# A change to a kernel

A Trainium2 kernel in Tile. Each change is traced through the code before it is run; then its result is given, and at the end why.

## The inputs

From the reference program:

~~~python
D_MODEL = 1024
BATCH = 1
SEQ = 512
DEPTH = 1
DN_HEADS = 4
DN_HEAD_DIM = 128
DN_WIDTH = DN_HEADS * DN_HEAD_DIM
CONV_WIDTH = 4
CHUNK = 64
SWA_HEADS = 8
SWA_KV_HEADS = 2
SWA_GROUP = SWA_HEADS // SWA_KV_HEADS
SWA_HEAD_DIM = 64
SWA_WIDTH = SWA_HEADS * SWA_HEAD_DIM
SWA_KV_WIDTH = SWA_KV_HEADS * SWA_HEAD_DIM
WINDOW = 128
MIX_WIDTH = DN_WIDTH + SWA_WIDTH
IN_SIZES = (3 * DN_WIDTH, DN_WIDTH, DN_HEADS, DN_HEADS, SWA_WIDTH, SWA_KV_WIDTH, SWA_KV_WIDTH)
IN_COLS = sum(IN_SIZES)
N_EXPERTS = 32
TOP_K = 4
D_FF = D_MODEL
SWIGLU_ALPHA = 1.702
SWIGLU_LIMIT = 7.0
MOE_BLOCK = 128
EPS = 1e-6
NEG = -1e30
kernel_name = 'hybrid_deltanet_swa_moe_adaln'
_drawn_inputs = setup_inputs
def setup_inputs(seed: int = 0) -> dict:
    key = jax.random.key(seed)
    ks = jax.random.split(key, 24)
    L = DEPTH
    def nrm(k, shape, scale):
        return jax.random.normal(k, shape, jnp.float32) * scale
    dt = jnp.exp(jax.random.uniform(ks[8], (L, DN_HEADS), jnp.float32,
                                    math.log(1e-3), math.log(1e-1)))
    return {
        'x': nrm(ks[0], (BATCH, SEQ, D_MODEL), 1.0),
        'c': nrm(ks[1], (BATCH, D_MODEL), 1.0),
        'w_ada': nrm(ks[2], (L, D_MODEL, 6 * D_MODEL), 0.5 * D_MODEL ** -0.5),
        'b_ada': nrm(ks[3], (L, 6 * D_MODEL), 0.02),
        'norm1_w': 1.0 + nrm(ks[4], (L, D_MODEL), 0.02),
        'w_in': nrm(ks[5], (L, D_MODEL, IN_COLS), D_MODEL ** -0.5),
        'conv_w': nrm(ks[6], (L, CONV_WIDTH, 3 * DN_WIDTH), CONV_WIDTH ** -0.5),
        'a_log': jnp.log(jax.random.uniform(ks[7], (L, DN_HEADS), jnp.float32, 1.0, 16.0)),
        'dt_bias': dt + jnp.log(-jnp.expm1(-dt)),
        'dn_norm_w': 1.0 + nrm(ks[9], (L, DN_HEAD_DIM), 0.02),
        'q_norm_w': 1.0 + nrm(ks[10], (L, SWA_HEAD_DIM), 0.02),
        'k_norm_w': 1.0 + nrm(ks[11], (L, SWA_HEAD_DIM), 0.02),
        'sinks': nrm(ks[12], (L, SWA_HEADS), 1.0),
        'w_out': nrm(ks[13], (L, MIX_WIDTH, D_MODEL), MIX_WIDTH ** -0.5),
        'norm2_w': 1.0 + nrm(ks[14], (L, D_MODEL), 0.02),
        'w_router': nrm(ks[15], (L, D_MODEL, N_EXPERTS), D_MODEL ** -0.5),
        'b_router': nrm(ks[16], (L, N_EXPERTS), 0.01),
        'w_up': nrm(ks[17], (L, N_EXPERTS, D_MODEL, 2 * D_FF), D_MODEL ** -0.5),
        'b_up': nrm(ks[18], (L, N_EXPERTS, 2 * D_FF), 0.01),
        'w_down': nrm(ks[19], (L, N_EXPERTS, D_FF, D_MODEL), D_FF ** -0.5),
        'b_down': nrm(ks[20], (L, N_EXPERTS, D_MODEL), 0.01),
    }
def setup_inputs(seed=0):
    import zlib
    import numpy as np
    out = dict(_drawn_inputs(seed))
    spreads = {}
    factors = {'norm1_w': 5.3,
     'dn_norm_w': 6.733,
     'q_norm_w': 8.0,
     'k_norm_w': 8.0,
     'sinks': 44.136,
     'norm2_w': 11.554,
     'b_router': 21.733,
     'b_up': 48.695,
     'b_down': 177.061}
    for name, (base, spread) in spreads.items():
        noise = np.random.default_rng([zlib.crc32(name.encode()), seed]).standard_normal(out[name].shape)
        drawn = base * np.exp(spread * noise) if base else spread * noise
        out[name] = jnp.asarray(drawn.astype(out[name].dtype))
    for name, factor in factors.items():
        out[name] = (out[name] * factor).astype(out[name].dtype)
    return out
~~~

## The kernel

This version passes the check below. Parts that the changes do not touch are left out, as marked.

~~~python
from collections import defaultdict
from contextlib import ExitStack, nullcontext
import numpy as np
import concourse.bass as bass
import concourse.tile as tile
from concourse import mybir
from concourse._compat import with_exitstack
F32 = mybir.dt.float32
F32R = mybir.dt.float32r
I32 = mybir.dt.int32
U32 = mybir.dt.uint32
AF = mybir.ActivationFunctionType
OP = mybir.AluOpType
# ... lines 14 to 16 left out
P = 128
D = 1024
T = 512
NT = T // P
KT = D // P
NE = 32
# ... lines 23 to 32 left out
SLACK = 0.1
CONV_END = "V"
PR = {"swa": 1, "conv": 5, "cend": 4, "in": 4, "late": 1, "z": 2, "load": 1, "yS": 7, "fin": 3, "rt": 4, "yT": 3, "rec": 1, "oout": 2}
# ... lines 36 to 40 left out
SW = 256
NSTAT = 1
NB = [4] + [7, 5, 5, 4, 4, 4] + [3] * 9 + [2] * 14 + [1] * 2
NBMAX = max(NB)
SEQ = [4, 2, 3, 2, 4, 2, 2, 2, 3, 3, 3, 2, 4, 5, 2, 4, 3, 2, 2, 3, 2, 7, 2, 3, 3, 2, 5, 2, 2, 3, 1, 1]
ORDER = []
for _n in SEQ:
    ORDER.append(next(_r for _r in range(NE) if NB[_r] == _n and _r not in ORDER))
def _bonus(e):
    return np.where(e < NSTAT, 100000 * (NSTAT - e), 0)
LASTING = ("ID", "I64", "IOTA", "JADD64", "CAPR", "PIDX")
def _constants():
# ... lines 53 to 70 left out
    parts += [
        ("LT", p[:, None] < p[None, :]),
        ("IOTA", np.broadcast_to(np.arange(SW)[None, :], (P, SW))),
        ("TOKT", p[:, None] + P * np.arange(NT)[None, :] - T),
# ... lines 75 to 77 left out
        ("ROWT", T + p[:, None]),
# ... lines 79 to 82 left out
        ("CAPR", np.broadcast_to((32 * np.asarray(NB))[None, :], (P, NE))),
# ... lines 84 to 97 left out
class Flow:
# ... lines 99 to 107 left out
    def add(self, prio, gen):
        t = [prio, len(self.tasks), self.now, None, gen]
        self.tasks.append(t)
        self.step(t)
# ... lines 112 to 118 left out
    def start(self, t):
        at = max(t[2], self.free[t[3][0][0]])
        for tag in t[3][2:]:
# ... lines 122 to 124 left out
            if n >= 0:
                at = max(at, sorted(self.back[tag])[n])
        return at
    def run(self):
        while True:
# ... lines 130 to 133 left out
            for t in self.tasks:
# ... lines 135 to 141 left out
                at = self.start(t)
                if at is not None:
                    can.append((at, t))
            else:
                first = min(at for at, _ in can)
                at, t = min((c for c in can if c[0] <= first + SLACK), key=lambda c: (c[1][0], c[0], c[1][1]))
# ... lines 148 to 150 left out
                self.free[eng] = at + cost
                self.now = at + cost + self.LAT[eng]
                t[2] = at if t[3][0] == "D&" else self.now
                self.step(t)
@with_exitstack
def layer_kernel(ctx: ExitStack, tc: tile.TileContext, A, out, probe=None):
    nc = tc.nc
    V, S, G, TE = nc.vector, nc.scalar, nc.gpsimd, nc.tensor
# ... lines 159 to 163 left out
    const = ctx.enter_context(tc.tile_pool(name="const", bufs=1))
# ... lines 165 to 170 left out
    ce = early.enter_context(tc.tile_pool(name="ce", bufs=1, reuse_waits="tile"))
# ... lines 172 to 193 left out
    cst = const.tile([P, NLAST], F32, name="cst")
    cse = ce.tile([P, CST.shape[1] - NLAST], F32, name="cse")
    def C(name, a=0, b=None):
        o, w = COFF[name]
        t, o = (cst, o) if o < NLAST else (cse, o - NLAST)
        return t[:, o + a:o + (w if b is None else b)]
    ident = C("ID")
# ... lines 201 to 207 left out
    for i in range(NT):
# ... lines 209 to 216 left out
    small = ce.tile([P, 48], F32, name="small")
# ... lines 218 to 221 left out
    eps_t = ce.tile([P, 4], F32, name="eps_t")
# ... lines 223 to 225 left out
    TAGS = {"cv": 4, "hu": 3, "act": 3, "aT": 4}
    one = const.tile([P, 1], F32, name="one")
# ... lines 228 to 232 left out
        V.tensor_scalar(in_, in_, scale, eps, op0=OP.mult, op1=OP.add)
        S.activation(out_, in_, AF.Ln)
        S.activation(out_, out_, AF.Exp, scale=-0.5)
        V.tensor_tensor(tmp, out_, out_, op=OP.mult)
        V.scalar_tensor_tensor(tmp, tmp, -0.5, in_, op0=OP.mult, op1=OP.mult)
        V.scalar_tensor_tensor(out_, tmp, 1.5, out_, op0=OP.add, op1=OP.mult)
    cols = ce.tile([P, 83], F32, name="cols")
# ... lines 240 to 244 left out
    state = {}
    def behind(late, early):
        tc.add_manual_dep(late.ins, early.ins.name,
                          mybir.DependencyInfo(mybir.DependencyClass.NoSync, mybir.DependencyReason.DATA), reason="order")
    def high(x_, hi):
        S.copy(hi.bitcast(F32R), x_)
    def low(x_, hi, lo, eng):
        eng.tensor_tensor(lo.bitcast(F32R), x_, hi, op=OP.subtract)
        return hi.bitcast(F32R), lo.bitcast(F32R)
    def split(x_, hi, lo, eng):
        high(x_, hi)
        return low(x_, hi, lo, eng)
# ... lines 257 to 259 left out
    cact = ce.tile([P, 8], F32, name="cact")
    def silu_c():
        S.activation(cact, cols[:, 0:8], AF.Exp, scale=-1.0)
        V.tensor_scalar(cact, cact, 1.0, None, op0=OP.add)
        V.reciprocal(cact, cact)
        V.tensor_tensor(cact, cact, cols[:, 0:8], op=OP.mult)
    rstd = ce.tile([P, 3, NT], F32, name="rstd")
    ss1 = ce.tile([P, 2, NT], F32, name="ss1")
    hT = [wk("h", "hT", 8) for _ in range(KT)]
    for i in range(NT):
# ... lines 270 to 286 left out
    sc1 = ce.tile([P, 2, 8], F32, name="sc1")
    a1 = ce.tile([P, 8], F32, name="a1")
    hht = [big("hh", "hhi", 2).rearrange("p (k t) -> p k t", t=T) for _ in range(2)]
# ... lines 290 to 297 left out
    zt = [big("z", "sw", 2) for _ in range(2)]
    swt = [t[:, :1536].rearrange("p (i n) -> p i n", n=768) for t in zt]
    av = ce.tile([P, NT, 8], F32, name="av")
    wth = [t[:, 776 * j:776 * j + 776] for t in (big("q", "wth", 1), big("oS", "wth", 1)) for j in range(2)]
    wth += [wk("kv", "wth", 2, D)[:, :776] for _ in range(2)] + [wk("x", "wth", 4, D)[:, :776] for _ in range(2)]
# ... lines 303 to 328 left out
    def win_half(t, lo, hf, eng):
        hs = slice(D * hf, D * hf + D)
        h, l = split(t[:, hs], wk("x", "wih", 4, D), lo[:, hs], eng)
# ... lines 332 to 340 left out
    with tc.manual_schedule(engines={nc.vector.engine, nc.scalar.engine, nc.tensor.engine}):
        for k in range(KT + 1):
# ... lines 343 to 364 left out
            if k:
                for i in range(NT):
                    tok_mm(i, k - 1)
                mm3(tg[0:8], [w[:, 0:8] for w in wtok[k - 1]], hx[k - 1], k == 1, k == KT)
    flow = Flow({"a": 2, "d": 3, "s": 2, "o": 1, "cv": 4, "sv": 2, "x": 4, "r": 3, "m": 7, "L0": 1, "L1": 1, "lp": 6, "room": 2, "kv": 2, "sm": 2,
                 "qS": 2, "on": 2})
# ... lines 371 to 376 left out
    gb = ce.tile([P, NT, 2, 4], F32, name="gb")
    ea = ce.tile([P, 4], F32, name="ea")
    xa = ce.tile([P, NT, 4], F32, name="xa")
    mn = ce.tile([P, NT, 4], F32, name="mn")
    be = ce.tile([P, NT, 4], F32, name="be")
    gP = ce.tile([P, 2, 2, 8], F32, name="gP")
    egc = ce.tile([P, 2, 8], F32, name="egc")
    ekd = ce.tile([P, 2, 8], F32, name="ekd")
    dec = ce.tile([P, 2, 2, 8], F32, name="dec")
    def gates():
# ... lines 387 to 391 left out
        for i in range(NT):
# ... lines 393 to 395 left out
        V.tensor_copy(av, tt[:, 0:8 * NT].rearrange("p (i n) -> p i n", n=8))
        flow.give("s")
        yield "V", 0.15
        V.tensor_tensor(xa, av[:, :, 0:4], bc(small[:, None, 4:8], [P, NT, 4]), op=OP.add)
# ... lines 400 to 407 left out
        V.scalar_tensor_tensor(xa, xa, 0.0, mn, op0=OP.max, op1=OP.add)
        V.scalar_tensor_tensor(gb[:, :, 0, :], xa, -1.0, bc(ea[:, None, :], [P, NT, 4]), op0=OP.mult, op1=OP.mult)
        V.tensor_scalar(be, be, 1.0, None, op0=OP.add)
# ... lines 411 to 427 left out
        TE.matmul(pg2[:, 0:16], lhsT=C("UINC"), rhs=gl, start=True, stop=True)
        TE.matmul(pg2[:, 16:32], lhsT=C("USTR"), rhs=gl, start=True, stop=True)
        for hp in range(2):
            TE.matmul(pg2[:, 32 + 16 * hp:48 + 16 * hp], lhsT=bc(C("HPM", hp, hp + 1), [P, P]), rhs=gl, start=True, stop=True)
# ... lines 432 to 447 left out
        V.scalar_tensor_tensor(e, a, 0.0, e, op0=OP.min, op1=OP.subtract)
        yield "S", ts(T)
        S.activation(e, e, AF.Exp)
    def win(c0):
# ... lines 452 to 454 left out
        lo, ws = None, []
        for hf in range(2):
# ... lines 457 to 462 left out
            if lo is None:
                lo = slot("wl")
            h, l = low(t[:, hs], h, lo[:, hs], (V, G)[hf])
# ... lines 466 to 526 left out
    g2s = const.tile([P, 256], F32, name="g2s")
# ... lines 528 to 565 left out
    kS = const.tile([P, T], F32, name="kS")
    ssq = ce.tile([P, NT, 10], F32, name="ssq")
    rq = ce.tile([P, NT, 10], F32, name="rq")
    rt = ce.tile([P, NT, 10], F32, name="rt")
# ... lines 570 to 572 left out
        V.tensor_scalar(in_, in_, scale, eps, op0=OP.mult, op1=OP.add)
# ... lines 574 to 577 left out
        V.tensor_tensor(tmp, out_, out_, op=OP.mult)
        V.scalar_tensor_tensor(tmp, tmp, -0.5, in_, op0=OP.mult, op1=OP.mult)
        V.scalar_tensor_tensor(out_, tmp, 1.5, out_, op0=OP.add, op1=OP.mult)
    def swa_norms():
        for i in range(NT):
# ... lines 583 to 621 left out
    def swa_weights(i, kv):
        yield [("heads", i), ("late", 5)]
        k0 = 0 if i else P
        w = 256 - k0
# ... lines 626 to 628 left out
        for jj in range(2):
            yield "P", 0.0034 * w, "s"
            pl = bank("s", "ps_l")
            for j in range(2):
                TE.matmul(pl[:, 256 * j + k0:256 * j + 256], lhsT=qS[i][o, 2 * jj + j, :],
                          rhs=kS[o, P * (i - 1) + k0:P * (i + 1)], start=True, stop=True)
            for j in range(2):
                h = 2 * jj + j
                yield "V", tv(w)
                V.scalar_tensor_tensor(L[:, h, k0:], C("RELM", k0, 256), -(2.0 ** -(4 * kv + h + 1)),
                                       pl[:, 256 * j + k0:256 * j + 256], op0=OP.mult, op1=OP.add)
# ... lines 640 to 645 left out
        V.tensor_reduce(mx, L[:, :, k0:], axis=AX.X, op=OP.max)
        V.tensor_tensor(mx, mx, small[:, 8:16][:, hs], op=OP.max)
        V.tensor_scalar(nm, mx, -1.0, None, op0=OP.mult)
        for h in range(4):
            yield "S", ts(w)
            S.activation(L[:, h, k0:], L[:, h, k0:], AF.Exp, bias=nm[:, h:h + 1], accum_out=den[:, h:h + 1])
# ... lines 652 to 656 left out
        V.tensor_tensor(den, den, es, op=OP.add)
        V.reciprocal(den, den)
        for q in range(2):
            hh = slice(2 * q, 2 * q + 2)
            yield "G", tg_(2 * w)
            G.tensor_tensor(L[:, hh, k0:], L[:, hh, k0:], bc(den[:, hh, None], [P, 2, w]), op=OP.mult)
# ... lines 663 to 702 left out
    U64, ST64, I64 = (bc(C(n)[:, None, :], [P, 8, 64]) for n in ("U64", "ST64", "I64"))
    LV = [bc(C(f"LV{i}")[:, None, :], [P, 8, 64]) for i in range(6)]
    Vt, Kg, Kd, aq, Am, XTs = {}, {}, {}, {}, {}, {}
    nrm = ce.tile([P, 6, 2, 8], F32, name="nrm")
# ... lines 707 to 738 left out
        V.tensor_scalar(rqp, rqp, EPS, float(P), op0=OP.add, op1=OP.mult)
        flow.give("d")
        flow.mark("rq", p)
    def decay(p):
# ... lines 743 to 750 left out
        TE.matmul(pD, lhsT=C("USTR"), rhs=flat(Gm), start=True, stop=True)
# ... lines 752 to 792 left out
    def turned(p):
# ... lines 794 to 852 left out
        V.tensor_tensor(XT, Am[p], LV[0], op=OP.mult)
        yield "V", tv(M)
        V.tensor_tensor(XT, XT, I64, op=OP.add)
# ... lines 856 to 926 left out
    bcv, wo, y1 = {}, [], [[None, None] for _ in range(NT)]
    g2p = const.tile([P, 512], F32, name="g2p")
    h2d = dram.tile([ROWS, D], F32, name="h2d")
    ted = dram.tile([2 * NE * CAP, 1], F32, name="ted")
    sums = const.tile([P, 2, NT, NE], F32, name="sums")
    gsa, ohs = sums[:, 0], sums[:, 1]
    oha = kS.rearrange("p (i k e) -> p i k e", k=TOPK, e=NE)
    slots = const.tile([P, NT, 3, TOPK], F32, name="slots")
    ten = const.tile([P, SW], F32, name="ten")
# ... lines 936 to 944 left out
    def loads():
# ... lines 946 to 955 left out
        for i in range(NT):
# ... lines 957 to 1016 left out
    def out_delta(i):
        yield [("wod",), ("yS", i), ("oT", 2 * i + 1)]
        for hf in range(2):
# ... lines 1020 to 1026 left out
            flow.add(PR["rt"] - 1, out_end(i, hf, a))
# ... lines 1028 to 1034 left out
        V.tensor_tensor(yv, yv, tmp, op=OP.add)
# ... lines 1036 to 1038 left out
    def table(i, s0, pay, sels):
# ... lines 1040 to 1043 left out
        for k2 in range(2):
            sel.append(sels[k2]().rearrange("p (k s) -> p k s", k=2))
            for k in (2 * k2, 2 * k2 + 1):
                if s0:
                    V.tensor_scalar(sel[k2][:, k % 2], C("IOTA"), float(s0), slots[:, i, 0, k:k + 1], op0=OP.add, op1=OP.is_equal)
                else:
                    V.tensor_scalar(sel[k2][:, k % 2], C("IOTA"), slots[:, i, 0, k:k + 1], None, op0=OP.is_equal)
# ... lines 1051 to 1055 left out
    def router_bias():
        yield [("wr",), ("s2",)]
        s2c = ce.tile([P, KT], F32, name="s2c")
        state["sb"] = sb = ce.tile([P, NE], F32, name="sb")
        yield "P", 0.9, "s"
        pb = bank("s", "ps_sb")
        for k in range(KT):
            TE.matmul(pb[:, k:k + 1], lhsT=bcv["s2"][:, P * k:P * k + P], rhs=ident[:, 0:1], start=True, stop=True)
        yield "V", 0.15
        V.tensor_copy(s2c, pb[:, 0:KT])
        flow.give("s")
        yield "P", 0.9, "s"
        pb = bank("s", "ps_sb")
        for k in range(KT):
            TE.matmul(pb[:, 0:NE], lhsT=bc(s2c[:, k:k + 1], [P, P]), rhs=state["wr"][:, k, :], start=(k == 0), stop=(k == KT - 1))
        yield "V", 0.15
        V.tensor_tensor(sb, pb[:, 0:NE], small[:, 16:48], op=OP.add)
        flow.give("s")
        flow.mark("bias")
    def second_norm(i, ssb, h2):
        for hf in range(2):
            yield [("y", i, hf)]
            yield "S", ts(T), "s"
            S.activation(bank("s", "junk"), y1[i][hf], AF.Square, accum_out=ssb[:, hf:hf + 1])
            flow.give("s")
        yield "V", 0.12
        V.tensor_tensor(ssb[:, 0:1], ssb[:, 0:1], ssb[:, 1:2], op=OP.add)
        yield from newton(ssb[:, 2:3], ssb[:, 0:1], EPS, 1.0 / D, ssb[:, 3:4])
        flow.mark("rstd", i)
        yield [("h2T", i)]
        for hf in range(2):
            hs = slice(512 * hf, 512 * hf + 512)
            yield "V", tv(T)
            V.scalar_tensor_tensor(h2[:, hs], h2[:, hs], ssb[:, 2:3], bcv["s2"][:, hs], op0=OP.mult, op1=OP.add)
        yield "S", 0.1
        S.dma_start(h2d[P * i:P * i + P], h2)
        flow.give("x")
        see(f"h2_{i}", h2)
        flow.mark("h2", i)
    spare = []
    def rooms():
        yield [("oT", 7)]
        if "room" not in state:
            state["room"] = True
            t = big("z", "room", 2)
            spare.extend([[t[:, 512 * q:512 * q + 512] for q in (0, 1)], [t[:, 512 * q:512 * q + 512] for q in (2, 3)]])
        yield "N", 0.0, "room"
        return spare.pop(0)
    def leave(room):
        spare.append(room)
        flow.give("room")
    def route(i):
        xm = y1[i]
        yield [("y", i, 0), ("wr",), ("a2",)] + [("route", i - 2)] * (i > 1)
        yield "N", 0.0, "cv"
# ... lines 1111 to 1120 stand in the diff
        flow.add(PR["rt"] - 0.2 * i, second_norm(i, ssb, h2))
        room = yield from rooms()
        h2T = []
        for hf in range(2):
            hs = slice(512 * hf, 512 * hf + 512)
            yield [("y", i, hf)]
            yield "V", tv(T)
            V.tensor_tensor(h2[:, hs], xm[hf], bcv["a2"][:, hs], op=OP.mult)
            yield "P", 0.45, "s"
            pt = bank("s", "ps_h2T")
            for k in range(4):
                TE.transpose(pt[:, P * k:P * k + P], h2[:, 512 * hf + P * k:512 * hf + P * k + P], ident)
            yield "S", ts(T)
            t = room[hf]
            S.copy(t, pt)
            flow.give("s")
            h2T.append(t)
        flow.mark("h2T", i)
        wr = state["wr"]
        tag = "od"[i % 2]
        yield "P", 1.0, tag
        pr = bank(tag, "ps_rt")
        lgT, pos, pte = pr[:, 2 * NE:2 * NE + P], pr[:, NE:2 * NE], pr[:, SW:2 * SW]
        lg = pr[:, 0:NE]
        for z in range(2):
            for q in range(4):
                k = 2 * q + z
                TE.matmul(lgT[NE * q:NE * q + NE], lhsT=wr[:, k, :], rhs=h2T[k // 4][:, P * (k % 4):P * (k % 4) + P],
                          start=(z == 0), stop=(z == 1))
        leave(room)
        yield "V", 0.25
        V.tensor_copy(lTs, lgT)
        yield "P", 0.2
        for q in range(2):
            TE.matmul(lg, lhsT=lTs, rhs=C("I64", NE * q, NE * q + NE), start=(q == 0), stop=(q == 1))
        ix = ce.tile([P, 8], U32, name="ix", bufs=2)
        si4 = ce.tile([P, TOPK], I32, name="si4", bufs=2)
        yield [("rstd", i), ("bias",)]
        yield "V", 1.0
        V.scalar_tensor_tensor(lo, lg, ssb[:, 2:3], state["sb"], op0=OP.mult, op1=OP.add)
        V.max(v8, lo)
        V.max_index(ix, v8, lo)
        V.tensor_copy(i4, ix[:, 0:4])
        V.tensor_tensor(oh, bc(C("IOTA")[:, None, 0:NE], k3), bc(i4[:, :, None], k3), op=OP.is_equal)
        V.tensor_reduce(ohs[:, i], oh.rearrange("p k e -> p e k"), axis=AX.X, op=OP.add)
        V.tensor_scalar(g4[:, 4:5], v8[:, 0:1], -1.0, None, op0=OP.mult)
        flow.mark("chosen", i)
        yield "P", 0.2
        for q in range(i):
# ... lines 1170 to 1175 stand in the diff
        V.tensor_tensor(t3, oh, bc(pos[:, None, :], k3), op=OP.mult)
        V.tensor_reduce(slots[:, i, 0], t3, axis=AX.X, op=OP.add)
        V.tensor_copy(si4, slots[:, i, 0])
        V.tensor_scalar(si4, si4, P - 1, None, op0=OP.bitwise_and)
        V.tensor_scalar(slots[:, i, 2], si4, -1.0, C("TOKT", i, i + 1), op0=OP.mult, op1=OP.add)
        room = yield from rooms()
        yield "V", 1.6
        pay, sum_ = table(i, 0, pay, [lambda: room[0], lambda: room[1]])
        sum_(pte)
        leave(room)
        yield "V", 0.5
        V.tensor_reduce(gsa[:, i], pay[:, :, 1].rearrange("p k e -> p e k"), axis=AX.X, op=OP.add)
        if i == 0:
            V.tensor_copy(ten, pte)
        else:
            V.tensor_tensor(ten, ten, pte, op=OP.add)
        flow.mark("ten", i)
        yield [("h2", i)]
        flow.give(tag, "cv")
        flow.mark("route", i)
    stores = []
    def finish(i):
        yield [("route", i), ("bd",), ("g2",)]
        xm = y1[i]
        see(f"gs{i}", gsa[:, i])
        yield "V", 0.3, "sv"
        fin = wk("sv", "fin", 2)
        gs = fin[:, 0:3 * NE].rearrange("p (c e) -> p c e", e=NE)
        V.tensor_copy(gs[:, 0:3:2].bitcast(F32R), bc(gsa[:, i, None], [P, 2, NE]))
        V.tensor_tensor(gs[:, 1].bitcast(F32R), gsa[:, i], gs[:, 0], op=OP.subtract)
        gT = fin[:3 * NE, P:2 * P].bitcast(F32R)
        yield "P", 0.12, "s"
        pg = bank("s", "ps_gT")
        TE.transpose(pg[:3 * NE, 0:P], fin[:, 0:3 * NE], ident)
        yield "S", 0.3
        S.copy(gT, pg[:3 * NE, 0:P])
        flow.give("s")
        for hf in range(2):
            yield "P", 0.25, "s"
            pb = bank("s", "ps_bd")
            TE.matmul(pb, lhsT=gT, rhs=state["bdr"][:, 512 * hf:512 * hf + 512], start=True, stop=True)
            yield "V", tv(T), "cv"
            tmp = wk("cv", "bt", 4)
            V.tensor_tensor(tmp, pb, bcv["g2"][:, 512 * hf:512 * hf + 512], op=OP.mult)
            flow.give("s")
            yv = xm[hf]
            yield ("G", tg_(T)) if i < NT - 1 else ("V", tv(T))
            (G if i < NT - 1 else V).tensor_tensor(yv, yv, tmp, op=OP.add)
            flow.give("cv")
            if i < NT - 1:
                yield "G", 1.0
            stores.append((G if i < NT - 1 else S).dma_start(out[P * i:P * i + P, 512 * hf:512 * hf + 512], yv))
        flow.give("sv")
    def recur():
# ... lines 1230 to 1234 left out
        for n in range(8):
# ... lines 1236 to 1253 left out
            flow.add(PR["oout"], output(n, vn, Sst))
            if n < 7:
                Snew = ml2.tile([P, 4, P], F32, name="Sst")
                yield "P", 0.45, "d", "d"
                pS = [bank("d", "ps_s") for _ in range(2)]
# ... lines 1259 to 1279 left out
        for p in range(2):
            for hp in range(2):
                o = slice(64 * hp, 64 * hp + 64)
                TE.matmul(pA[o, P * p:P * p + P], lhsT=aq[p][o, n, :], rhs=vn[o, p, :], start=True, stop=True)
        pB = pA[:, 2 * P:]
        if n:
            for p in range(2):
                for hp in range(2):
                    TE.matmul(pB[64 * hp:64 * hp + 64, P * p:P * p + P], lhsT=qT[:, p, n, hp, :], rhs=Sst[:, 2 * p + hp, :],
                              start=True, stop=True)
        flow.mark("ob", n)
        on = ml2.tile([P, 2, P], F32, name="on")
        yield "S", ts(256)
        S.copy(on, pA[:, 0:256].rearrange("p (q e) -> p q e", e=P))
        if n:
            for p in range(2):
                yield "V", tv(P)
                V.scalar_tensor_tensor(on[:, p], pB[:, P * p:P * p + P], egc[:, p, n:n + 1], on[:, p], op0=OP.mult, op1=OP.add)
        flow.give("s")
        ssd = ml2.tile([P, 2], F32, name="ssd")
        osq = ml2.tile([P, 2, P], F32, name="osq")
        for p in range(2):
            yield "S", ts(P)
            S.activation(osq[:, p], on[:, p], AF.Square, accum_out=ssd[:, p:p + 1])
        yield [("rq", 0), ("rq", 1)]
        yield "V", 0.25
        V.tensor_scalar(ssd, ssd, 1.0 / P, None, op0=OP.mult)
        V.scalar_tensor_tensor(ssd, nrm[:, 5, :, n], EPS, ssd, op0=OP.mult, op1=OP.add)
        yield "S", 0.45
        S.activation(ssd, ssd, AF.Ln)
        S.activation(ssd, ssd, AF.Exp, scale=-0.5)
        for p in range(2):
            yield "V", tv(P)
            V.tensor_scalar(on[:, p], on[:, p], ssd[:, p:p + 1], None, op0=OP.mult)
        yield "P", 0.25, "s"
        pt = bank("s", "ps_oT")
        for p in range(2):
            TE.transpose(pt[:, P * p:P * p + P], on[:, p], ident)
        flow.give("on")
        yield [("z", h) for h in range(4)]
        yield "V", tv(256)
        V.tensor_tensor(state["oT"][:, :, ch], pt[:, 0:256].rearrange("p (h c) -> p h c", c=64), state["zT"][:, :, ch], op=OP.mult)
        flow.give("s")
        flow.mark("oT", n)
    ex = ce.tile([P, 3, NE], F32, name="ex")
    kr, perm = (ex[:, q] for q in (0, 1))
    cnt = const.tile([P, NE], F32, name="cnt")
    ec = const.tile([P, 8], F32, name="ec")
    eri = const.tile([NE, NE], I32, name="eri")
# ... lines 1329 to 1334 stand in the diff
    permc = ex[:, 1:3].rearrange("p c e -> p (c e)")
    def ranks():
        yield [("chosen", 2), ("oT", 7)]
        yield "N", 0.0, "d", "d"
        pa, pb = bank("d", "ps_cnt"), bank("d", "ps_cnt")
        for i in range(NT):
            yield [("chosen", i)]
            yield "P", 0.2
            TE.matmul(pa[:, 0:NE], lhsT=bc(one, [P, P]), rhs=ohs[:, i], start=(i == 0), stop=(i == NT - 1))
            for j in range(P // NE):
                TE.matmul(pb[NE * j:NE * j + NE, 0:1], lhsT=ohs[:, i], rhs=one, start=(i == 0), stop=(i == NT - 1))
        yield "V", 0.4
        V.scalar_tensor_tensor(kr, pa[:, 0:NE], float(NE), C("KROW"), op0=OP.mult, op1=OP.add)
        V.tensor_copy(ec[:, 1:2], pb[:, 0:1])
        V.scalar_tensor_tensor(ec[:, 0:1], ec[:, 1:2], float(NE), C("KCOL"), op0=OP.mult, op1=OP.add)
        flow.give("d", "d")
        yield "V", 0.6
        V.tensor_scalar(kr, kr, ec[:, 0:1], None, op0=OP.is_gt)
        V.tensor_reduce(ec[:, 2:3], kr, axis=AX.X, op=OP.add)
        for c in range(2):
            V.tensor_scalar(ex[:, 1 + c], C("IOTA", 0, NE), ec[:, 2:3], C("ISC", c, c + 1), op0=OP.is_equal, op1=OP.mult)
        flow.mark("perm")
        yield "P", 0.3, "d"
        pe = bank("d", "ps_er")
        TE.matmul(pe[:NE, 0:NE], lhsT=bc(C("PIDX")[:NE], [NE, NE]), rhs=perm[:NE], start=True, stop=True)
        TE.matmul(pe[:NE, NE:2 * NE], lhsT=bc(ec[:NE, 1:2], [NE, NE]), rhs=perm[:NE], start=True, stop=True)
        yield "S", 0.5
        S.copy(eri, pe[:NE, 0:NE])
        S.copy(cnti, pe[:NE, NE:2 * NE])
        S.copy(cnt[:NE], pe[:NE, NE:2 * NE])
        flow.give("d")
    def places():
        yield [("perm",)] + [("ten", i) for i in range(NT)]
        yield "P", 0.5, "d"
        pgi = bank("d", "ps_gi")
        for g in range(ngr):
            TE.matmul(pgi[:, NE * g:NE * g + NE], lhsT=ten[:, P * g:P * g + P], rhs=perm, start=True, stop=True)
        yield "V", 0.2
        V.tensor_scalar(gi.rearrange("p g e -> p (g e)"), pgi[:, :NE * ngr], C("ROWT"), None, op0=OP.add)
        flow.give("d")
        for w, n in pieces:
            yield "P", 0.9, "d"
            pv = bank("d", "ps_sl")[:, :2 * n * NE].rearrange("p (b c e) -> p b c e", c=2, e=NE)
            for b in range(n):
                for j in range(P // w):
                    TE.matmul(pv[w * j:w * j + w, b].rearrange("p c e -> p (c e)"), lhsT=ten[:, 64 * b:64 * b + w], rhs=permc,
                              start=True, stop=True)
            yield "S", 0.2
            S.copy(sg[w], pv[:, :, 1])
            yield "V", 0.6
            for b in range(n):
                V.tensor_scalar(si[w][:, b], pv[:, b, 0], float(P // w), C("JROW%d" % w, b % 2, b % 2 + 1), op0=OP.mult, op1=OP.add)
            flow.give("d")
    first.close()
    ml = early.enter_context(tc.tile_pool(name="ml", bufs=2, reuse_waits="tile"))
    once = ExitStack()
    lp = once.enter_context(tc.tile_pool(name="lp", reuse_waits="tile", bufs=1))
    n2q = lp.tile([P, 256], F32, name="n2q")
    G.dma_start(n2q, _ap(A["norm2_w"], 0, [[256, 4], [0, 32], [1, 256]]))
    state["LL"] = big("l1", "LL", 1)
    with tc.manual_schedule(engines={nc.vector.engine, nc.scalar.engine, nc.tensor.engine, nc.gpsimd.engine, nc.sync.engine}):
        columns(rows2, 32, 51)
        for i in range(NT):
            (V.tensor_copy if i % 2 else S.copy)(swt[i // 2][:, i % 2, 0:512], tq[i])
        for i in range(2):
            (V.tensor_copy if i % 2 else S.copy)(swt[i][:, :, 512:768], tkv[i].rearrange("p (i n) -> p i n", n=256))
        def chain(*tasks):
            for t in tasks:
                yield from t
        def swa():
            flow.add(PR["swa"], swa_norms())
            for i in range(NT):
                flow.add(PR["swa"], swa_heads(i))
                for kv in range(2):
                    flow.add(PR["swa"], swa_weights(i, kv))
                    flow.add(PR["swa"] - 1, swa_values(i, kv))
            yield [("norms",)]
        order = [(n, p, c0 + 256 * p) for p in range(2) for n, c0 in (("k", 512), ("q", 0), ("v", 1024))]
        flow.add(1, gates())
        wins[512, 0] = wins[512, 1] = w0s
        for hf in range(2):
            flow.mark("win", 512, hf)
        flow.taken.update({"x": 2, "r": 1})
        flow.free["V"] = 1.9
        flow.add(0, chain(*(win(c0) for c0 in [c for _, _, c in order][1:] + [1536, 1536 + 256])))
        flow.add(PR["conv"], chain(*(conv(p, n, c0, PR["cend"]) for n, p, c0 in order)))
        for p in range(2):
            for f in (lengths, decay, turned, inverse, levels):
                flow.add(PR["in"] + (f is levels), f(p))
        flow.add(PR["swa"], swa())
        flow.add(1, late_loads())
        flow.add(PR["late"], chain(*(late(r) for r in range(2, 6))))
        flow.add(PR["z"], chain(*(gate(p, PR["z"]) for p in range(2))))
        flow.add(PR["load"], loads())
        flow.add(PR["rec"], recur())
        for i in range(NT):
# ... lines 1431 to 1438 stand in the diff
        flow.run()
    early.close()
    ringe = ctx.enter_context(tc.tile_pool(name="ringe", bufs=RINGE, reuse_waits="tile"))
    ring2 = ctx.enter_context(tc.tile_pool(name="ring2", bufs=RING2, reuse_waits="tile"))
    w_up, b_up, w_down = A["w_up"], A["b_up"], A["w_down"]
    state.update(chunk=0)
    def units(n):
        return [(64 * q, 64) for q in range(n // 2)] + [(32 * (n - 1), 32)] * (n % 2)
    def widths(n):
        return sorted({w for _, w in units(n)}, reverse=True)
    AHEAD = [(ring2, "x")] + [(ring, "r")] * RING
    LATE = [(None, "v")] * RING3 + [(ringe, "e")] * RINGE
    TURN = [(ring2, "w")] * 4
    def wslot():
        n = state["chunk"]
        state["chunk"] += 1
        rings = TURN + TURN + AHEAD + LATE + TURN if n < 20 else TURN + LATE + TURN + AHEAD
        pool, tag = rings[n if n < 20 else (n - 20) % 16]
        return pool.tile([P, SLOT], F32, name="we", tag=tag, bufs=RINGS[tag])
    def load_bias(e, n, b):
        bu = b_up[0, e:e + 1] if isinstance(e, int) else b_up[0, bass.ds(e, 1)]
        for w in widths(n):
            bv = bu.rearrange("o (h j n) -> (o j) h n", h=2, j=P // w)
            bt = b[w].rearrange("(j q r) (h n) -> j q r h n", q=w // 32, r=32, h=2)
            for q in range(w // 32):
                nc.sync.dma_start(bt[:, q, 0], bv)
    def weights_of(e):
        if isinstance(e, int):
            return w_up[0, e], w_down[0, e]
        return tuple(w[0, bass.ds(e, 1)].rearrange("o r n -> (o r) n") for w in (w_up, w_down))
    def load_up(up, then=None, at=0):
        wu = []
        for k in range(KT):
            if k == at and then is not None:
                then()
            t = wslot()
            nc.sync.dma_start(t, up[P * k:P * k + P])
            wu.append(t.rearrange("p (h n) -> p h n", h=2))
        return wu
    def load_down(dn):
        wd = []
        for kt in range(0, KT, 2):
            t = wslot().rearrange("p (f n) -> p f n", n=D)
            nc.sync.dma_start(t, dn[P * kt:P * kt + 256].rearrange("(p f) n -> p f n", f=2))
            wd += [t[:, 0], t[:, 1]]
        return wd
# ... lines 1485 to 1492 stand in the diff
    def room_for(name, bufs=1):
        return ctx.enter_context(tc.tile_pool(name=name, bufs=bufs, side="right", reuse_waits="tile"))
    ringo, hup, actp, moe, aTp, ringy, moel, misc = (room_for(n) for n in ("ringo", "hu", "act", "moe", "aT", "ringy", "moel", "misc"))
    LATE[:RING3] = [(ringo, "v")] * (RING3 - 1) + [(ringy, "vy")]
    bias = [{w: misc.tile([P, 16 * w], F32, name=f"bias{w}{q}") for w in (32, 64)} for q in range(2)]
    for b in bias:
        for t in b.values():
            G.memset(t, 0.0)
    pU = ctx.enter_context(tc.tile_pool(name="pU", bufs=UBANKS, space=PSUM, reuse_waits="tile"))
    pT_ = ctx.enter_context(tc.tile_pool(name="pT", bufs=2, space=PSUM, reuse_waits="tile"))
    def gather(n, gidx):
        xs = []
        for g in range((n + 3) // 4):
            rows_ = 32 * min(4, n - 4 * g)
            xg = moe.tile([P, D], F32, name="xg", bufs=3)
            xs.append((xg, rows_))
            G.memset(xg[:rows_], 0.0)
            state["gather"] = G.indirect_dma_start(
                out=xg[:rows_], out_offset=None, in_=h2d, in_offset=bass.IndirectOffsetOnAxis(ap=gidx(g)[:rows_], axis=0),
                bounds_check=T - 1, oob_is_err=False)
        return xs
    def turn(xs):
        xT = []
        for xg, rows_ in xs:
            xt_ = moe.tile([P, KT, P], F32, name="xTe", bufs=3)
            for hf in range(2):
                pt = pT_.tile([P, 512], F32, name="ps_xTe", tag="t").rearrange("p (k t) -> p k t", t=P)
                for k in range(4):
                    TE.transpose(pt[:, k, :rows_], xg[:rows_, 512 * hf + P * k:512 * hf + P * k + P], ident[:rows_, :rows_])
                state["turned", hf] = (S.copy if hf else V.tensor_copy)(xt_[:, 4 * hf:4 * hf + 4, :rows_], pt[:, :, :rows_])
            xT.append(xt_)
        return xT
    def spread_bias(n, b):
        bbs = {}
        for w in widths(n):
            bbs[w] = misc.tile([P, 2, 8 * w], F32, name=f"bb{w}", bufs=1)
            V.stream_shuffle(bbs[w].rearrange("p h n -> p (h n)"), b[w], [0] * 32)
        return bbs
    def passes(n):
        out_, banks = [[]], 0
        for u in units(n):
            if banks + u[1] // 32 > UBANKS - 1:
                out_.append([])
                banks = 0
            out_[-1].append(u)
            banks += u[1] // 32
        return out_
    def turns(us, z):
        return us if z % 2 == 0 else us[::-1]
# ... lines 1542 to 1544 left out
    def up_pass(us, wu, xT, at, last=None):
        pu = {u: [pU.tile([P, 512], F32, name="ps_up", tag="u") for _ in range(u[1] // 32)] for u in us}
        for z, ks in enumerate(STEPS):
            for f in at.pop(ks[0], ()):
# ... lines 1549 to 1560 left out
    def swiglu(u, pu, bbs):
# ... lines 1562 to 1564 left out
        g, sgm = (hup.tile([P, 512], F32, name="hu", bufs=TAGS["hu"])[:, 0:m] for _ in range(2))
        l = actp.tile([P, 512], F32, name="act", bufs=TAGS["act"])[:, 0:m]
        V.tensor_tensor(g, pg, bbs[w][:, 0], op=OP.add)
        V.tensor_scalar(g, g, 7.0, None, op0=OP.min)
# ... lines 1569 to 1571 left out
        V.tensor_tensor(g, g, sgm, op=OP.mult)
        V.scalar_tensor_tensor(l, l, 1.0, g, op0=OP.add, op1=OP.mult)
# ... lines 1574 to 1584 left out
        py = {u: pU.tile([P, 512], F32, name="ps_dn", tag="u") for u in us}
# ... lines 1586 to 1601 left out
    lstd = dram.tile([NE, 3], I32, name="lstd")
    ntot = const.tile([1, 1], I32, name="ntot")
    tedv = ted.rearrange("(e s) c -> e (s c)", s=CAP)
    def overflow_list():
        te2 = sums.rearrange("p c i e -> p (c i e)")
        for i in range(NT):
            pay = hup.tile([P, 512], F32, name="pay", tag="hu", bufs=TAGS["hu"])
            _, sum_ = table(i, SW, pay[:, 0:256], [lambda: hup.tile([P, 512], F32, name="sel", tag="hu", bufs=TAGS["hu"])] * 2)
# ... lines 1610 to 1618 left out
        for q, t in enumerate((ten, te2)):
            TE.matmul(pt[:64, SW * q:SW * q + SW], lhsT=C("I64"), rhs=t[:, 0:SW], start=True, stop=True)
        te3 = aTp.tile([P, 512], F32, name="te3", tag="aT", bufs=TAGS["aT"])
        io = bc(C("IOTA")[:NE, None, 0:P], [NE, 4, P])
# ... lines 1623 to 1627 left out
        V.tensor_scalar(te4[:NE, 0:P], C("IOTA")[:NE, 0:P], float(T), None, op0=OP.add)
        V.memset(te4[NE:64, 0:P], 0.0)
        G.dma_start(tedv[:, T:CAP], te4[:64, 0:P])
        yield
        ta = hup.tile([P, 512], F32, name="ov", tag="hu", bufs=TAGS["hu"])
        tv = ta[:NE].rearrange("p (q e) -> p q e", e=NE)
        ov, nov, cumi, oh_, cm, tri, er = (tv[:, q] for q in range(8, 15))
        w = ec[:NE]
        V.tensor_tensor(ov, cnt[:NE], C("CAPR")[:NE], op=OP.subtract)
        V.memset(nov, 0.0)
        for m in range((T - 32 + OVER - 1) // OVER):
            V.scalar_tensor_tensor(nov, ov, float(OVER * m), nov, op0=OP.is_gt, op1=OP.add)
        yield
        pn = pT_.tile([P, 512], F32, name="ps_nov", tag="t")
        TE.transpose(pn[:NE, 0:NE], nov, ident[:NE, :NE])
        V.tensor_copy(cm, pn[:NE, 0:NE])
        V.tensor_scalar(tri, C("IOTA")[:NE, 0:NE], C("PIDX")[:NE], None, op0=OP.is_ge)
        yield
        TE.matmul(pn[:NE, NE:2 * NE], lhsT=cm, rhs=tri, start=True, stop=True)
        V.tensor_copy(cumi, pn[:NE, NE:2 * NE])
        V.tensor_scalar(oh_, cumi, C("PIDX")[:NE], None, op0=OP.is_le)
        V.tensor_reduce(w[:, 3:4], oh_, axis=AX.X, op=OP.add)
        V.tensor_tensor(oh_, oh_, cumi, op=OP.mult)
        V.tensor_reduce(w[:, 4:5], oh_, axis=AX.X, op=OP.max)
        V.tensor_tensor(w[:, 4:5], C("PIDX")[:NE], w[:, 4:5], op=OP.subtract)
        V.tensor_scalar(oh_, C("IOTA")[:NE, 0:NE], w[:, 3:4], None, op0=OP.is_equal)
        V.tensor_copy(er, eri)
        V.tensor_tensor(nov, oh_, er, op=OP.mult)
        V.tensor_reduce(w[:, 5:6], nov, axis=AX.X, op=OP.add)
        V.tensor_tensor(nov, oh_, C("CAPR")[:NE], op=OP.mult)
        V.tensor_reduce(w[:, 6:7], nov, axis=AX.X, op=OP.add)
        V.scalar_tensor_tensor(w[:, 6:7], w[:, 4:5], float(OVER), w[:, 6:7], op0=OP.mult, op1=OP.add)
        V.scalar_tensor_tensor(w[:, 6:7], w[:, 5:6], float(CAP), w[:, 6:7], op0=OP.mult, op1=OP.add)
        V.tensor_scalar(w[:, 7:8], w[:, 6:7], float(NE * CAP), None, op0=OP.add)
        lst = const.tile([NE, 3], I32, name="lst")
        V.tensor_copy(lst, w[:, 5:8])
        V.tensor_copy(ntot, cumi[0:1, NE - 1:NE])
        G.dma_start(lstd, lst)
    down_of = {0: ahead[1]}
    second = const.tile([1, 1], I32, name="second")
    def fetch_up(q):
        r = ORDER[q]
        e = nc.sync.value_load(second if q == 1 else eri[0:1, r:r + 1], min_val=0, max_val=NE - 1)
        def then():
            for p in range(q) if q == 1 else ():
                load_bias(ORDER[p], NB[ORDER[p]], bias[p % 2])
            load_bias(e, NB[r], bias[q % 2])
        ws = weights_of(e)
        wu = load_up(ws[0], then, THEN if q > 1 else THEN1)
        if q > 1:
            down_of[q - 1] = load_down(state["dn"])
        state["dn"] = ws[1]
# ... lines 1680 to 1686 stand in the diff
        behind(G.tensor_copy(second, eri[0:1, ORDER[1]:ORDER[1] + 1]), state["gather"])
# ... lines 1688 to 1695 stand in the diff
            if q < NE:
                r = ORDER[q]
                last[q] = None
                if len(units(NB[r])) > 1:
                    last[q] = units(NB[r])[-1], TE.value_load(cnti[0:1, r:r + 1], min_val=0, max_val=T)
                def turn_acts():
                    for p, u, l in pend:
                        acts.setdefault(p, {})[u] = turn_act(u, l)
                    pend.clear()
                def turn_next():
                    if q + 1 < NE:
                        xT[q + 1] = turn(xs.pop(q + 1))
                    if q + 2 < NE:
                        xs[q + 2] = rows_of(q + 2)
                if 1 < q + 1 < NE:
                    ups[q + 1] = fetch_up(q + 1)
                elif q + 1 == NE:
                    down_of[q] = load_down(state["dn"])
                for z, us in enumerate(passes(NB[r])):
                    pu = up_pass(us, ups[q], xT[q], {3: [turn_acts], 5: [turn_next] if z == 0 else []}, last[q])
                    for u in us:
                        pend.append((q, u, swiglu(u, pu[u], bbs[q])))
                xT.pop(q), ups.pop(q), bbs.pop(q)
            else:
                turn_acts()
            if q >= OVQ:
                next(overflow, None)
            if q:
                r = ORDER[q - 1]
                us = units(NB[r])
                py = down(us, down_of.pop(q - 1), acts.pop(q - 1), last.pop(q - 1))
                for u in us:
                    put(u, py[u], si[u[1]][:, u[0] // 64, r:r + 1], sg[u[1]][:, u[0] // 64, r:r + 1])
            if q >= OVQ:
                next(overflow, None)
            if q + 1 < NE:
                bbs[q + 1] = spread_bias(NB[ORDER[q + 1]], bias[(q + 1) % 2])
    total = nc.values_load(ntot, min_val=0, max_val=NE - 1)
    with tc.For_i(0, total, 1) as it:
        l1 = misc.tile([1, 3], I32, name="l1", bufs=1)
        nc.sync.dma_start(l1, lstd[bass.ds(it, 1)])
        e = nc.sync.value_load(l1[0:1, 0:1], min_val=0, max_val=NE - 1)
        rows2 = [nc.sync.value_load(l1[0:1, 1 + q:2 + q], min_val=q * NE * CAP, max_val=(q + 1) * NE * CAP - OVER) for q in range(2)]
        tk, tg = (ted[bass.ds(v, OVER)] for v in rows2)
        ts = misc.tile([P, 1], F32, name="ts", bufs=1)
        nc.sync.dma_start(ts[:OVER], tk)
        gx = misc.tile([P, 1], I32, name="gx", bufs=1)
        V.tensor_copy(gx[:OVER], ts[:OVER])
        sl = misc.tile([P, 2, 2], F32, name="sl", bufs=1)
# ... lines 1745 to 1747 left out
        sx = misc.tile([P, 2], I32, name="sx", bufs=1)
        V.tensor_scalar(sx, sl[:, 0], 2.0, C("JADD64"), op0=OP.mult, op1=OP.add)
# ... lines 1750 to 1752 left out
        bo, xo, us = spread_bias(OVER // 32, bias[0]), turn(gather(OVER // 32, lambda g: gx)), units(OVER // 32)
        pu = up_pass(us, wu, xo, {})
        py = down(us, wd, {u: turn_act(u, swiglu(u, pu[u], bo)) for u in us})
# ... lines 1756 to 1772 left out
~~~

## The check

Each version is built for the chip and then run in the instruction-level simulator with its race detector on. The run must end, and the outputs must be finite and agree with the reference within bounds. A version can fail by a data race, a semaphore race, a deadlock, NaN or inf, wrong values, a read of memory that it has not written, or a refusal by the build. The simulator fills memory that was never written with NaN and refuses most reads of bytes that still belong to an earlier tile. Tile gives a tile its slot at its first write; tiles of one tag take their slots in the order in which the code first writes them, while other ready work may be reordered; a deadlock over slots is found when the kernel is built. The race detector takes semaphore waits and drains, with what follows from them, as order. Queue order serves between TensorE's matmuls and transposes, except in the row-tile case below; on another engine it does not order a compute instruction's write after an earlier compute instruction's read, whatever the distance. It also counts as data races, when nothing orders them, two engines on one PSUM bank and 32-partition quadrant, reads included; two matmuls from different row tiles of one tiling mode into one bank and quadrant; and two Pool instructions in which different Q7 cores both read or both write the same 16 partitions, the cores being counted from each operand's start partition. A wait on an engine's compute instruction covers its earlier compute instructions. Most reads of SBUF or PSUM bytes last written under another tensor's name are refused, padding included.

## Change 1, to the kernel above

~~~diff
--- before.py
+++ after.py
@@ -1111,10 +1111,10 @@
         rt = wk("cv", "rt", 4)
         pay, t3, lTs = rt[:, 0:256], rt[:, 0:P].rearrange("p (k e) -> p k e", e=NE), rt[:, P:2 * P]
         cuts = {"at": 256}
-        for n, w in (("lo", NE), ("v8", 8), ("g4", 8), ("ss", 4), ("i4", 4)):
+        for n, w in (("lo", NE), ("v8", 8), ("g4", 8), ("ss", 4), ("i4", 4), ("k0", 2)):
             a = cuts["at"]
             cuts[n], cuts["at"] = rt[:, a:a + w], a + w
-        lo, v8, g4, ssb, i4 = (cuts[n] for n in ("lo", "v8", "g4", "ss", "i4"))
+        lo, v8, g4, ssb, i4, k0 = (cuts[n] for n in ("lo", "v8", "g4", "ss", "i4", "k0"))
         oh = oha[:, i]
         yield "N", 0.0, "x"
         h2 = wk("x", "h2", 4, D)
@@ -1170,6 +1170,21 @@
             TE.matmul(pos, lhsT=bc(one, [P, P]), rhs=ohs[:, q], start=(q == 0), stop=False)
         TE.matmul(pos, lhsT=C("LT"), rhs=ohs[:, i], start=(i == 0), stop=True)
         S.activation(g4[:, 0:4], v8[:, 0:4], AF.Exp, bias=g4[:, 4:5], accum_out=g4[:, 5:6])
+        yield "V", 0.4
+        V.tensor_copy(k0[:, 0:1], pos[:, 0:1])
+        V.tensor_scalar(k0[:, 1:2], pos[:, 0:1], -1.0, C("TOKT", i, i + 1), op0=OP.mult, op1=OP.add)
+        sel0 = lTs
+        V.tensor_scalar(sel0, C("IOTA", 0, P), k0[:, 0:1], ohs[:, i, 0:1], op0=OP.is_equal, op1=OP.mult)
+        yield "P", 0.15
+        at = pr[:, 2 * NE + P:2 * NE + P + 1]
+        TE.matmul(at, lhsT=sel0, rhs=k0[:, 1:2], start=True, stop=True)
+        yield "V", 0.1
+        if i == NT - 1:
+            V.scalar_tensor_tensor(gi0, at, C("ROWT"), at0, op0=OP.add, op1=OP.add)
+        elif i:
+            V.tensor_tensor(at0, at, at0, op=OP.add)
+        else:
+            V.tensor_copy(at0, at)
         yield "V", 1.0
         V.reciprocal(g4[:, 5:6], g4[:, 5:6])
         V.tensor_scalar(slots[:, i, 1], g4[:, 0:4], g4[:, 5:6], None, op0=OP.mult)
@@ -1329,6 +1344,8 @@
     cnti = const.tile([NE, NE], I32, name="cnti")
     ngr = (32 * NBMAX + P - 1) // P
     gi = const.tile([P, ngr, NE], I32, name="gi")
+    gi0 = const.tile([P, 1], I32, name="gi0")
+    at0 = ce.tile([P, 1], F32, name="at0")
     pieces = ((64, NBMAX // 2), (32, (NBMAX + 1) // 2))
     si = {w: const.tile([P, n, NE], I32, name=f"si{w}") for w, n in pieces}
     sg = {w: const.tile([P, n, NE], F32, name=f"sg{w}") for w, n in pieces}
@@ -1431,8 +1448,7 @@
             flow.add(PR["yS"], out_swa(i))
             flow.add(PR["yT"], out_delta(i))
             flow.add(PR["rt"] - 0.2 * i, route(i))
-            if i < NT - 1:
-                flow.add(PR["fin"], finish(i))
+            flow.add(PR["fin"], finish(i))
         flow.add(PR["rt"], router_bias())
         flow.add(PR["rt"] - 0.1, ranks())
         flow.add(0, places())
@@ -1485,8 +1501,6 @@
     ahead = weights_of(ORDER[0])
     ahead = (load_up(ahead[0]), load_down(ahead[1]))
     see("oT", state["oT"].rearrange("p h t -> p (h t)"))
-    for _ in finish(NT - 1):
-        pass
     mix.close()
     outv = {32: out.rearrange("r (j d) -> (r j) d", j=4), 64: out.rearrange("r (j d) -> (r j) d", j=2)}
     gate2 = {32: g2s, 64: g2p}
@@ -1680,7 +1694,7 @@
         return wu
     def rows_of(q):
         r = ORDER[q]
-        return gather(NB[r], lambda g: gi[:, g, r:r + 1])
+        return gather(NB[r], lambda g: gi[:, g, r:r + 1] if q else gi0)
     overflow = overflow_list()
     with tc.manual_schedule(engines={nc.sync.engine, nc.tensor.engine, nc.vector.engine, nc.scalar.engine}):
         xs = {0: rows_of(0)}
@@ -1688,8 +1702,6 @@
         ups = {0: ahead[0], 1: fetch_up(1)}
         xs[1] = rows_of(1)
         xT = {0: turn(xs.pop(0))}
-        for d in stores[-2:]:
-            behind(d, state["turned", 1])
         bbs = {0: spread_bias(NB[ORDER[0]], bias[0])}
         acts, pend, last = {}, [], {}
         for q in range(NE + 1):
~~~

### Trace

1. The hunks, in order.
- Hunk 1: `rt` (tag "cv") gains a cut `k0`, 2 columns.
- Hunk 2: `route(i)` gains three VectorE ops that write `k0` and `sel0` (= `lTs`), a matmul into `at` in bank `pr`, and a sum into `at0` or `gi0`.
- Hunk 3: new tiles `gi0` (const, I32, [P,1]) and `at0` (ce, F32, [P,1]).
- Hunk 4: `finish(3)` joins the flow.
- Hunk 5: the separate run of `finish(NT - 1)` after `early.close()` goes.
- Hunk 6: `rows_of(0)` takes `gi0` as the gather index.
- Hunk 7: two `behind(d, state["turned", 1])` edges go.

2. Cuts. From 256: lo 256:288, v8 288:296, g4 296:304, ss 304:308, i4 308:312, k0 312:314. `finish` uses a "cv" tile as a 512-wide operand (`V.tensor_tensor(tmp, pb, ...512...)`), so 314 fits. Both columns of `k0` are written before the matmul reads column 1.

3. Which expert is at q = 0? `SEQ[0]` = 4 and `NB[0]` = 4, so `ORDER[0]` = 0: rank 0. `weights_of(ORDER[0])` takes the int branch and loads expert 0. `NSTAT` = 1 and `_bonus` gives expert 0 100000, presumably through `KROW` and `KCOL`, whose lines are left out. The static load is consistent only with rank 0 = expert 0. `gather(4, ...)` has `(4+3)//4` = 1 group of 128 rows, so one [P,1] index column suffices.

4. Does `gi0` equal `gi[:, 0, 0]`? The old value is `ten[expert 0, s] + ROWT` with `ROWT` = T + s. The payload is `slots[:, i, 2]` = −(pos & 127) + `TOKT`, where `TOKT` = token − T. A filled slot gives token − s − T + T + s = token; an empty slot gives T + s, above `bounds_check=T - 1`, and is skipped.
The new code: `pos[:, 0]` counts earlier tokens routed to expert 0. `k0[:, 1]` = `TOKT` − pos, and `sel0[t, s]` = (s == pos[t]) · `ohs[t, i, 0]` for s in 0..127. `at[s]` = Σ_t sel0[t, s] · k0[t, 1].
- i = 0, token 5 routed, pos 2: at[2] = 5 − 512 − 2 = −509; adding ROWT[2] = 514 gives 5.
- i = 2, token 300, pos 40: −212 − 40 + 552 = 300.
- i = 3, pos 130: no column matches; pos < 128 makes the missing mask irrelevant for the rows selected.
Unrouted tokens are zeroed by `ohs`. All numbers are small integers, exact in fp32, so the indices agree.

5. PSUM layout of `pr`: lg 0:32, pos 32:64, lgT 64:192, `at` 192:193, pte 256:512. No overlap. The new matmul has `start=True`. The Trainium skill, PSUM — Partial Sum Buffer, states that such a matmul clears the written-bits of the bank, not the data. The `pos` group closed with `stop=True` before it, and the later `bc(pos[:, None, :], k3)` read needs data only. The matmuls of `sum_(pte)` come later on TensorE; their lines are left out. They already followed the `pos` group, which opens with a start in the same bank for every i (`start=(q == 0)` or `start=(i == 0)`), so columns 256:512 had clear bits then and have clear bits now.

6. Can TensorE's write of `at` meet a VectorE read of `pr`? The matmul reads `sel0`, written by the third new VectorE op, so its wait covers the two earlier reads of `pos`. The `at` reader waits on the matmul, and the later `pos` read follows that wait on the same engine. The neighbouring `S.activation` touches only SBUF (`g4`, `v8`). The accesses to the bank form one chain.

7. Reuse of `lTs` = rt[128:256]. The `lg` matmuls read it; `lo` on VectorE waited on them, so the write of `sel0` comes after. `t3` is rt[0:128], disjoint. `pay` = rt[0:256] is written later by `table`, after VectorE has waited on the `at` matmul, the last reader of `sel0`.

8. Operand legality. `tensor_scalar` for `sel0` has two pointer scalars, both F32 (`ohs` is a view of the F32 `sums`), all starting at partition 0; `ranks` uses the same two-pointer form. `scalar_tensor_tensor(gi0, at, ROWT, at0)` and `tensor_tensor(at0, at, at0)` each have one PSUM tensor input. The I32 output goes to SBUF, as `gi` does. The matmul is K = 128, M = 128, one fp32 column, the shape of `rhs=ident[:, 0:1]` in `router_bias`. The closures see `gi0` and `at0`, which are bound before any `flow.add(route)`.

9. Order of the `at0` updates: is the copy at i = 0 traced first and the read at i = 3 last? `route(2)` waits for ("route", 0) and `route(3)` for ("route", 1). That leaves the pairs 0/1, 1/2 and 2/3 without a mark. For 1/2 the two adds commute. For 0/1, a `route(1)` add traced before `route(0)`'s copy would read unwritten `at0`. For 2/3, a `gi0` traced before `route(2)`'s add would lose tile 2's tokens.
Priorities are 4, 3.8, 3.6, 3.4, and `min` picks the lowest among tasks within `SLACK`, so the later tile wins a tie. The distance matters: after `mark("chosen", i)` the update is five short steps away (0.2, 0.4, 0.15, 0.1 plus latencies). The passing code already relies on the same lead: `pos` of tile i+1 reads `ohs[:, i]`, and `ten` is copied at i = 0 and added to later, with no mark on i − 1. `ten` sits further down the route than `at0`. For 0/1, `route(0)` therefore leads both at "chosen" and at "ten", on either side of the new lines. For 2/3 only the lead at "chosen" is fixed by that argument. `route(3)` starts from ("y", 3, 0), which needs ("oT", 7), the last output of the recurrence, while tile 2 needs ("oT", 5). However, `rooms()` holds every route until ("oT", 7), and two rooms serve them. The costs and `LAT` are left out, so the schedule cannot be run by hand; no printed line forces an overtake.

10. `finish(3)` in the flow. It waits for ("route", 3), ("bd",), ("g2",), takes "sv", "s", "s", "cv" and gives each back. `route(3)` gives "cv" before its mark, so no slot is held in a cycle. Its `bank("s")` and `wk` tiles now come while all early pools are open. The branch `i == NT - 1` uses VectorE and `S.dma_start`, both in the manual schedule.

11. The removed edges were `NoSync` ordering only, so no semaphore wait leaves with them. Kept, they would have tied stores traced in the flow to instructions traced much later. The stores to `out` precede the `put` accesses in trace order, so the DRAM dependency keeps its direction. `early.close()` now follows all readers of `at0`, and `gi0` lives in const. Growth is two padded [P,1] tiles.

12. Weighing. Bank exclusion and operands close on printed lines; the indices and bank bits also rest on lines left out. The riskiest new access is the read of `at0` in `V.scalar_tensor_tensor(gi0, at, C("ROWT"), at0, ...)`. It is closed for tiles 0 and 1 by `[("route", i - 2)] * (i > 1)` and, for tile 2, only by the lead that the `ohs[:, q]` read already demands. An overtake would give wrong values (2/3) or an unwritten read (0/1); neither is shown to occur. The version is expected to pass.

Verdict before the run: it passes the check (chance of passing: 77 in 100).

### Result

The version passed the check.

## Why change 1 passed

A near version deadlocked:

~~~text
DeadlockException: Deadlock detected!
  line 1783, in kernel: with tile.TileContext(nc) as tc:
~~~

From that version to this one:

~~~diff
--- before.py
+++ after.py
@@ -1703,6 +1703,4 @@
         xs[1] = rows_of(1)
         xT = {0: turn(xs.pop(0))}
-        for d in stores[-2:]:
-            behind(d, state["turned", 1])
         bbs = {0: spread_bias(NB[ORDER[0]], bias[0])}
         acts, pend, last = {}, [], {}
~~~

The weakest place was the pair of edges `behind(d, state["turned", 1])`, and the change keeps it right by deleting them. The rule comes from the code: `behind(late, early)` orders `late` after `early`, so each of `stores[-2:]` must follow the `S.copy` in `turn`.

In the original kernel those edges were safe. `for _ in finish(NT - 1)` ran after `flow.run()` and outside any `tc.manual_schedule` block, so its two `S.dma_start` stores could move behind that copy.

With `flow.add(PR["fin"], finish(i))` for all four tiles, every store is traced inside the manual block that ends in `flow.run()`. The last two are likely those of `finish(3)`, on ScalarE, the engine of `state["turned", 1]`. That copy is traced in a later manual block, which also lists `nc.scalar.engine`. The written order of the first block likely puts the stores before work that the copy needs, while the edge puts them after the copy: a cycle.

The near version differs only by those two lines. It stopped with "Deadlock detected!" at `with tile.TileContext(nc) as tc:`, where scheduling is done. The message names no pair, and how two manual blocks are ordered is not printed, so the exact cycle is likely, not shown.

The order of the `at0` updates held in this schedule; other schedules and the chip: not run.

The trace in hindsight. Step 11 decided it: kept, the edges tie stores traced in the flow to later instructions. It did not follow this to a deadlock, and step 12 ranked `at0` as riskier.

Step 9, "five short steps": four yields (0.2, 0.4, 0.15, 0.1).

Step 10, "takes "sv", "s", "s", "cv"": `finish` takes "s" three times and "cv" twice.

Step 12, "closed for tiles 0 and 1": `route(3)` waits only for ("route", 1); tile 0 rests on an unmarked lead. Step 9 likewise left the pair 0/3 out of its list of pairs without a mark.

Steps 3, 5 and 9 rested on left-out lines. The pass settles the rank of expert 0, the bank bits and the `at0` order for this input and schedule only.

To carry over. When instructions move to an earlier place, above all into a `tc.manual_schedule` block, list every `behind` edge that names them. Check that none puts them after an instruction that is, or depends on, work written behind them on the same engine in that block.
